# A change to a kernel

A Trainium2 kernel in Tile. Each change is traced through the code before it is run; then its result is given, and at the end why.

## The inputs

From the reference program:

~~~python
D_MODEL = 1024
BATCH = 1
SEQ = 512
DEPTH = 2
GRID_W = 64
CTX_LEN = 256
HEAD_DIM = 64
N_HEADS = D_MODEL // HEAD_DIM
HEADS_A = N_HEADS // 2
HEADS_B = N_HEADS - HEADS_A
GQA_GROUP = 4
KV_A = HEADS_A // GQA_GROUP
KV_B = HEADS_B // GQA_GROUP
WINDOW = 128
Q_BLOCK = 128
HEADS_C = D_MODEL // (2 * HEAD_DIM)
FFN_HIDDEN = ((8 * D_MODEL // 3 + 255) // 256) * 256
ROPE_THETA = 10000.0
EPS = 1e-6
NEG_INF = -1e30
N_EVEN = (DEPTH + 1) // 2
N_ODD = DEPTH // 2
EVEN_IN = (HEADS_A + 2 * KV_A + HEADS_B + 2 * KV_B) * HEAD_DIM
EVEN_OUT = (HEADS_A + HEADS_B) * HEAD_DIM
ODD_IN = 3 * 2 * HEADS_C * HEAD_DIM
ODD_OUT = HEADS_C * 2 * HEAD_DIM
kernel_name = "hybrid_dit_window_axial_diff_prefix"
_drawn_inputs = setup_inputs
def setup_inputs(seed: int = 0) -> dict:
    key = jax.random.key(seed)
    ks = jax.random.split(key, 26)
    f32 = jnp.float32
    def nrm(k, shape, s):
        return jax.random.normal(k, shape, f32) * s
    def gain(k, shape):
        return 1.0 + 0.02 * jax.random.normal(k, shape, f32)
    D, F, d = D_MODEL, FFN_HIDDEN, HEAD_DIM
    return {
        "x": nrm(ks[0], (BATCH, SEQ, D), 1.0),
        "c": nrm(ks[1], (BATCH, D), 1.0),
        "ctx": nrm(ks[2], (BATCH, CTX_LEN, D), 1.0),
        "c_ctx": nrm(ks[3], (D,), 1.0),
        "mod_w": nrm(ks[4], (DEPTH, D, 6 * D), 0.5 * D ** -0.5),
        "mod_b": nrm(ks[5], (DEPTH, 6 * D), 0.02),
        "norm_mix_w": gain(ks[6], (DEPTH, D)),
        "norm_ffn_w": gain(ks[7], (DEPTH, D)),
        "ev_w_in": nrm(ks[8], (N_EVEN, D, EVEN_IN), D ** -0.5),
        "ev_w_out": nrm(ks[9], (N_EVEN, EVEN_OUT, D), EVEN_OUT ** -0.5),
        "ev_qn_a": gain(ks[10], (N_EVEN, d)),
        "ev_kn_a": gain(ks[11], (N_EVEN, d)),
        "ev_qn_b": gain(ks[12], (N_EVEN, d)),
        "ev_kn_b": gain(ks[13], (N_EVEN, d)),
        "ev_sink_a": nrm(ks[14], (N_EVEN, HEADS_A), 0.5),
        "od_w_in": nrm(ks[15], (N_ODD, D, ODD_IN), D ** -0.5),
        "od_w_out": nrm(ks[16], (N_ODD, ODD_OUT, D), ODD_OUT ** -0.5),
        "od_qn": gain(ks[17], (N_ODD, d)),
        "od_kn": gain(ks[18], (N_ODD, d)),
        "od_lq1": nrm(ks[19], (N_ODD, d), 0.1),
        "od_lk1": nrm(ks[20], (N_ODD, d), 0.1),
        "od_lq2": nrm(ks[21], (N_ODD, d), 0.1),
        "od_lk2": nrm(ks[22], (N_ODD, d), 0.1),
        "od_subln": gain(ks[23], (N_ODD, 2 * d)),
        "ffn_w_in": nrm(ks[24], (DEPTH, D, 2 * F), D ** -0.5),
        "ffn_w_out": nrm(ks[25], (DEPTH, F, D), F ** -0.5),
    }
def setup_inputs(seed=0):
    import zlib
    import numpy as np
    out = dict(_drawn_inputs(seed))
    spreads = {}
    factors = {'norm_mix_w': 8.0,
     'norm_ffn_w': 6.625,
     'ev_qn_a': 8.0,
     'ev_kn_a': 8.0,
     'ev_qn_b': 8.0,
     'ev_kn_b': 8.0,
     'ev_sink_a': 8.0,
     'od_qn': 8.0,
     'od_kn': 8.0,
     'od_lq1': 8.0,
     'od_lk1': 8.0,
     'od_lq2': 37.516,
     'od_lk2': 8.0,
     'od_subln': 197.35}
    for name, (base, spread) in spreads.items():
        noise = np.random.default_rng([zlib.crc32(name.encode()), seed]).standard_normal(out[name].shape)
        drawn = base * np.exp(spread * noise) if base else spread * noise
        out[name] = __import__('jax').numpy.asarray(drawn.astype(out[name].dtype))
    for name, factor in factors.items():
        out[name] = (out[name] * factor).astype(out[name].dtype)
    return out
~~~

## The kernel

This version passes the check below. Parts that the changes do not touch are left out, as marked.

~~~python
import math
from contextlib import ExitStack
import numpy as np
import concourse.bass as bass
import concourse.tile as tile
from concourse import mybir
from concourse._compat import with_exitstack
F32 = mybir.dt.float32
F32R = mybir.dt.float32r
BF16 = mybir.dt.bfloat16
AF = mybir.ActivationFunctionType
ALU = mybir.AluOpType
AX = mybir.AxisListType
AP = bass.AP
P = 128
D = 1024
KT = D // P
SEQ = 512
CTX = 256
NT = (SEQ + CTX) // P
NTX = SEQ // P
TOK = SEQ + CTX
HD = 64
FFN = 2816
NF = FFN // P
# ... lines 26 to 29 left out
CTX_FIRST = (4, 5, 0, 1, 2, 3)
# ... lines 31 to 40 left out
    return AP(ap.tensor, ap.offset + step, dims[:-1] + [[2 * step, n // 2], [-step, 2]])
def bc(ap, pos, n):
    dims = [list(d) for d in ap.ap]
    return AP(ap.tensor, ap.offset, dims[:pos] + [[0, n]] + dims[pos:])
def dram_rows(ap, n=P):
    return AP(ap.tensor, ap.offset, [[0, n]] + [list(d) for d in ap.ap])
@with_exitstack
def backbone(es: ExitStack, tc: tile.TileContext, x, c, ctx, c_ctx, mod_w, mod_b, norm_mix_w, norm_ffn_w,
             ev_w_in, ev_w_out, ev_qn_a, ev_kn_a, ev_qn_b, ev_kn_b, ev_sink_a,
             od_w_in, od_w_out, od_qn, od_kn, od_lq1, od_lk1, od_lq2, od_lk2, od_subln,
             ffn_w_in, ffn_w_out, consts, masks, rope, out):
    nc = tc.nc
    PSUM = bass.MemoryType.PSUM
# ... lines 54 to 62 stand in the diff
        marks[ins.ins.engine] = ins.ins
        return ins
    def behind_marks():
        stack = ExitStack()
        for ins in marks.values():
            stack.enter_context(tc.issue_after(ins))
        return stack
    def phase_pool(name, side="left"):
        return tc.tile_pool(name=name, bufs=1, side=side, reuse_waits="tile")
    class Pool:
        def __init__(self, name, side="left"):
            self.cm = phase_pool(name, side)
            self.pool = self.cm.__enter__()
        def close(self):
            self.cm.__exit__(None, None, None)
    def raw_tile(shape, name):
        return keep.tile(shape, F32, name=name, tag="raw", bufs=2)
    def acc_tile(name, n=512, one=None):
        if one is None:
            one = turn["acc"] = 1 - turn["acc"]
        return p_1.tile([P, 512], F32, name=name, tag=f"acc{one}")[:, :n]
    def tr_tile(name, shape, dt=F32, one=None):
        if one is None:
            one = turn["tr"] = 1 - turn["tr"]
        return p_1.tile(shape, dt, name=name, tag=f"tr{one}")
    def f32(ap):
        return ap.bitcast(F32)
# ... lines 90 to 92 left out
    rows = start.pool.tile([48, P], F32, name="rows")
    nc.scalar.dma_start(rows[0:8, :], c.rearrange("o (k p) -> (o k) p", p=P))
    nc.scalar.dma_start(rows[8:16, :], c_ctx.rearrange("(k p) -> k p", p=P))
    nc.scalar.dma_start(rows[16:32, :], norm_mix_w.rearrange("l (k p) -> (l k) p", p=P))
    nc.scalar.dma_start(rows[32:48, :], norm_ffn_w.rearrange("l (k p) -> (l k) p", p=P))
# ... lines 98 to 101 left out
    nc.scalar.copy(identr, ident)
    identb = cp.tile([P, P], BF16, name="identb")
    nc.scalar.copy(identb, ident)
# ... lines 105 to 107 left out
    nc.scalar.copy(maskb, mk)
    neghalf = cp.tile([P, 8], F32, name="neghalf")
    nc.gpsimd.memset(neghalf, -0.5)
    nc.scalar.activation(rows[0:16, :], rows[0:16, :], AF.Silu)
    pcol = tr_tile("pcol", [P, 48])
    nc.tensor.transpose(pcol, rows, ident[0:48, 0:48])
    cols = cp.tile([P, 48], F32, name="cols")
    nc.vector.tensor_copy(cols, pcol)
    pb = tr_tile("pb", [P, 96])
    nc.tensor.transpose(pb, brows, ident[0:96, 0:96])
    bcol = cp.tile([P, 2, 6, KT], F32, name="bcol")
    nc.vector.tensor_copy(bcol.rearrange("p l j k -> p (l j k)"), pb)
    s_pad = cp.tile([P, KT, 32], F32, name="s_pad")
    nc.gpsimd.memset(s_pad, 0.0)
    nc.vector.tensor_copy(s_pad[:, :, 0:2], cols[:, 0:16].rearrange("p (i k) -> p k i", i=2))
# ... lines 123 to 128 left out
    modc = [cp.tile([P, 6, KT, 2], F32, name=f"modc{l}") for l in range(2)]
    aff = [cp.tile([P, 2, KT, 2], F32, name=f"aff{l}") for l in range(2)]
    def mod_chunk(l, part, n, new_tile, pool, bank, wide=None, room=("modr", 1)):
        width, pieces = 256, 2
        c0 = part * D + n * width
        ps = p_1.tile([P, width], F32, name="mod", tag=bank) if wide is None else \
            wide.tile([P, 1024], F32, name="mod", tag="sc")[:, :width]
        kp = KT // pieces
        ws = []
        for pc in range(pieces):
# ... lines 139 to 141 left out
            ws.append(w)
        for i, k in enumerate([*range(kp, KT), *range(kp)]):
            j = i % 4
            nc.tensor.matmul(ps[32 * j:32 * j + 32, :], s_pad[:, k, :], ws[k // kp][:, k % kp, :],
                             start=i < 4, stop=i >= 4, tile_position=(0, 32 * j))
        r = pool.tile([P, width], F32, name="modr", tag=room[0], bufs=room[1])
        nc.scalar.copy(r, ps)
        nb = width // P
        k0, k1 = n * nb, (n + 1) * nb
        pt = p_1.tile([P, nb, P], F32, name="modcol", tag=bank)
        for b in range(nb):
            nc.tensor.transpose(pt[:, b, :], r[:, b * P:(b + 1) * P], ident)
        sums = small.tile([P, nb, 2], F32, name="modsum", tag="modsum", bufs=2)
        nc.vector.tensor_reduce(sums, pt.rearrange("p b (j c) -> p b c j", j=4)[:, :, 0:2, :], AX.X, ALU.add)
        add_mod(l, part, k0, k1, sums, 2)
    def mod_chunks_by_pool(chunks, pool):
        width = 256
        all_accs = []
        for l, part, n, streams in chunks:
            c0 = part * D + n * width
            accs = [pool.tile([P, width], F32, name="ma", tag="ma", bufs=4) for _ in range(streams)]
            for pc in range(2):
# ... lines 164 to 166 left out
                for i, acc in reversed(list(enumerate(accs))):
                    pr = pool.tile([P, 4, width], F32, name="modp", tag="mp", bufs=1) if i else w
                    for k in range(4):
                        kk = 8 * i + 4 * pc + k
                        nc.scalar.activation(pr[:, k], w[:, k], AF.Copy, scale=cols[:, kk:kk + 1])
# ... lines 172 to 177 left out
            all_accs.extend(accs)
        ps = tr_tile("modrow", [P, width])
        for j, acc in enumerate(all_accs):
# ... lines 181 to 185 left out
        ps = tr_tile("modcol", [P, 2, m])
# ... lines 187 to 201 left out
    def gate_row(l, part, i, pool, bank=None):
        ps = tr_tile("gps", [KT, P])
        nc.tensor.transpose(ps, modc[l][:, part, :, i], ident)
        row = small.tile([KT, P], F32, name="grow", tag="grow", bufs=2)
        nc.vector.tensor_copy(row, ps)
        mem = dram.tile([KT, P], F32, name="gmem", tag="gmem", bufs=2)
        nc.sync.dma_start(mem, row)
        g = pool.tile([P, D], F32, name=f"g{i}", tag=f"g{i}")
        nc.sync.dma_start(g, dram_rows(mem.rearrange("k p -> (k p)")))
        return g
# ... lines 212 to 222 left out
    def norm_steps(t, xt, l, f, pool, tags=(("nh", 2), ("nhc", 2)), room=None):
# ... lines 224 to 232 left out
        hi, lo = tile_T(0, t), tile_T(1, t)
        for g in range(2):
            pt = tr_tile("npt", [P, 4, P])
# ... lines 236 to 248 left out
        for _ in norm_steps(*args, **kw):
# ... lines 250 to 256 left out
    def unit(pool, views, shape, bufs, name, sub=None, new_tile=raw_tile):
        raw = new_tile(shape, name + "r")
        for dst, src in views(raw):
            nc.sync.dma_start(dst, src)
        if callable(pool):
            hi, lo = pool(shape)
        else:
            p_hi, p_lo = pool if isinstance(pool, tuple) else (pool, pool)
            hi = p_hi.tile(shape, F32R, name=name + "h", tag="whi", bufs=bufs)
            lo = p_lo.tile(shape, F32R, name=name + "l", tag="wlo", bufs=bufs)
# ... lines 267 to 356 left out
    def residual(xt, ps, g, n, pool=None, eng=nc.vector, rb=2):
# ... lines 358 to 360 left out
    def split(pool, src, shape, tag, bufs):
        hi = pool.tile(shape, F32R, name=tag + "h", tag=tag + "h", bufs=bufs)
        lo = pool.tile(shape, F32R, name=tag + "l", tag=tag + "l", bufs=bufs)
# ... lines 364 to 366 left out
    def weights0(b, wp, sub, new_tile=raw_tile):
        qc, kc, vc = ((b * 256, 512 + 64 * b, 640 + 64 * b) if b < 2 else
                      (768 + (b - 2) * 256, 1280 + 64 * (b - 2), 1408 + 64 * (b - 2)))
        ws = []
# ... lines 371 to 379 left out
    def in_proj0(b, ws, tabs, wp, st, qp):
# ... lines 381 to 386 left out
        for t in CTX_FIRST:
# ... lines 388 to 403 left out
            def late(t=t, qd=qd, kd=kd):
                pt = tr_tile("qpt", [P, 4, P], F32R)
# ... lines 406 to 417 left out
    def attend0(b, t, state, o_t, sink, negsink, mp):
# ... lines 419 to 438 left out
        for hp in range(2):
# ... lines 440 to 442 left out
            for hh in range(2):
                sc = p_sc.tile([P, 1024], F32, name="sc", tag="sc")
# ... lines 445 to 463 left out
                es_ = small.tile([P, 2], F32, name="es", tag="es")
# ... lines 465 to 470 left out
        for kc in range(nk):
            pt = tr_tile("ppt", [P, 4, P], one=kc % 2)
# ... lines 473 to 511 left out
    def in_proj1(h, tabs, wp, st, wh, qp):
        wc, tb = tabs
        ws = []
# ... lines 515 to 526 left out
        for t in CTX_FIRST:
# ... lines 528 to 548 left out
            def late(t=t, nq=nq, qd=qd if nq else None, kd=kd):
                if nq:
                    pt = tr_tile("qpt", [P, 2, 2, P], F32R)
# ... lines 552 to 566 left out
    def attend1(h, t, state, o_t, nlam, subln, mp):
# ... lines 568 to 571 left out
        for a in range(2):
            sc = p_sc.tile([P, 1024], F32, name="sc", tag="sc")
# ... lines 574 to 590 left out
        for g0, m in ((0, 4), (4, 2)):
            pt = tr_tile("ppt", [P, 4, P])
# ... lines 593 to 614 left out
    class OutProj:
        def __init__(self, l, units, o_t, xs):
            self.l, self.units, self.ws, self.o_t, self.xs, self.g = l, units, [], o_t, xs, {}
# ... lines 618 to 623 left out
        def operand(self, t, k0=0, k1=KT):
# ... lines 625 to 630 left out
            while k0 < k1:
                m = min(4, k1 - k0)
                pt = tr_tile("opt", [P, 4, P])[:, :m]
# ... lines 634 to 639 left out
            if k1 == KT:
                self.xs[t] = load_x(t, True)
        def some(self, ps, t, n, ks, first, last):
            ohi, olo = tile_T(0, t), tile_T(1, t)
            for k in ks:
                a, b = (z[:, n * 512:(n + 1) * 512] for z in self.ws[k])
                nc.tensor.matmul(ps, ohi[:, k, :], a, start=k == first, stop=False)
                nc.tensor.matmul(ps, ohi[:, k, :], b, start=False, stop=False)
                self.at = nc.tensor.matmul(ps, olo[:, k, :], a, start=False, stop=k == last)
        def begin(self, t, n, bank, ks=range(KT)):
            ps = acc_tile("ops", one=bank)
            self.some(ps, t, n, ks, ks[0], None)
            return ps
        def end(self, ps, t, n, ks, pool=None, add=nc.vector):
            self.some(ps, t, n, ks, None, ks[-1])
            residual(self.xs[t], ps, self.g[0 if t < NTX else 1], n, pool, add, 1)
        def sum(self, t, n, bank=None, pool=None, add=nc.vector, ks=range(KT)):
            ps = acc_tile("ops", one=bank)
            self.some(ps, t, n, ks, ks[0], ks[-1])
            residual(self.xs[t], ps, self.g[0 if t < NTX else 1], n, pool, add, 1)
        def sums(self, t, bank=None, pool=None, add=nc.vector, order=(range(KT), range(KT))):
            for n in range(2):
                self.sum(t, n, bank, pool, add, order[n])
        def last_sums(self, t):
            ohi, olo = tile_T(0, t), tile_T(1, t)
            ps = p_sc.tile([P, 1024], F32, name="ops", tag="sc")
            for k in range(KT):
                for x, j, q in ((ohi, 0, 0), (ohi, 1, 1), (olo, 0, 2)):
                    for n in range(2):
                        c = slice(n * 512, (n + 1) * 512)
                        nc.tensor.matmul(ps[:, c], x[:, k, :], self.ws[k][j][:, c],
                                         start=k == 0 and q == 0, stop=k == KT - 1 and q == 2)
            for n in range(2):
                residual(self.xs[t], ps[:, n * 512:(n + 1) * 512], self.g[0 if t < NTX else 1], n)
    def ffn(l, xs, ntok, wp, fp, done, mods=()):
        n_tok = ntok * P
        segs = [(0, SEQ)] + ([(SEQ, TOK)] if ntok > NTX else [])
        first_segs = segs if ntok > NTX else [(0, SEQ // 2), (SEQ // 2, SEQ)]
        g = None
        wo, hid = [], []
        for p in range(NF // 2):
            def w_in(c0, name):
                res = []
                for u in range(2):
                    def views(raw, u=u):
                        yield raw, ffn_w_in[l, u * 512:(u + 1) * 512, c0:c0 + 256].rearrange(
                            "(j p) n -> p j n", p=P)
                    res.append(unit(wp[0].pool, views, [P, 4, 256], 4, name))
                return res
            wg, wu = w_in(p * 256, "wg"), w_in(FFN + p * 256, "wu")
            for j in range(2):
                def views(raw, j=j):
                    yield raw, ffn_w_out[l, (2 * p + j) * P:(2 * p + j + 1) * P, :]
                wo.append(unit(wp[1].pool, views, [P, D], 4, "wd"))
            def half(j, w, ps, sgs):
                for sg in sgs:
                    for k in range(KT):
                        whi, wlo = (z[:, k % 4, j * P:(j + 1) * P] for z in w[k // 4])
                        for a, b, q in ((whi, 0, 0), (whi, 1, 1), (wlo, 0, 2)):
                            for s0, s1 in sg:
                                nc.tensor.matmul(ps[:, s0:s1], a, cols_T(b, s0, s1)[:, k, :],
                                                 start=k == 0 and q == 0, stop=k == KT - 1 and q == 2)
            def places():
                if ntok > NTX:
                    return [p_sc.tile([P, 1024], F32, name=name, tag="sc")[:, :n_tok] for name in ("pg", "pu")]
                both = p_sc.tile([P, 1024], F32, name="pgu", tag="sc")
                return both[:, :SEQ], both[:, SEQ:]
            ps = []
            if p == 0 and ntok == NTX:
                ps = [places() for j in range(2)]
                for s in first_segs:
                    for j in range(2):
                        for w, z in zip((wg, wu), ps[j]):
                            half(j, w, z, [[s]])
            for j in range(2):
                if not (p == 0 and ntok == NTX):
                    ps.append(places())
                    if p == 0 and j == 0:
                        for s in first_segs:
                            for w, z in zip((wg, wu), ps[j]):
                                half(j, w, z, [[s]])
                    else:
                        for w, z in zip((wg, wu), ps[j]):
                            half(j, w, z, [segs])
                pg, pu = ps[j]
                sg = fp.tile([P, n_tok], F32, name="sg", tag="sg", bufs=1)
                nc.scalar.activation(sg, pg, AF.Silu)
                nc.vector.tensor_mul(pu, sg, pu)
                hid.append(split(fp, pu, [P, n_tok], "hd", 4))
            for i, mod in enumerate(mods[0] if p == 0 and mods else ()):
                mod_chunk(*mod, lambda shape, name: fp.tile(shape, F32, name=name, tag="mw", bufs=2), fp, f"tr{i % 2}", room=("ma", 4))
            if p and mods and mods[p]:
                mod_chunks_by_pool(mods[p], fp)
            if g is None:
                g = [gate_row(l, 5, i, fp) for i in range(2 if ntok > NTX else 1)]
            if p == NF // 2 - 2:
# ... lines 736 to 738 left out
            for t in CTX_FIRST[:ntok] if ntok > NTX else range(ntok):
                for n in range(2):
                    if whole and t == CTX_FIRST[0]:
                        ps = tr_tile("dps", [P, 512])
                    elif whole:
# ... lines 744 to 750 left out
                        nc.tensor.matmul(ps, hh, a, start=j == 0, stop=False)
                        nc.tensor.matmul(ps, hh, b, start=False, stop=False)
                        nc.tensor.matmul(ps, hl, a, start=False, stop=j == nj - 1)
                    residual(xs[t], ps, g[0 if t < NTX else 1], n)
                    if p == NF // 2 - 1:
                        done(t, n)
            wo, hid = [], []
    class Pinned:
        def __init__(self, eng):
            self.eng = eng
        def __getattr__(self, name):
            op = getattr(self.eng, name)
# ... lines 763 to 769 stand in the diff
        pe, dve, act, pool = (Pinned(e) for e in (nc.tensor, nc.vector, nc.scalar, nc.gpsimd))
        sub, add = ALU.subtract, ALU.add
        first_hid = [fp.tile([P, SEQ], F32R, name=f"hd{z}", tag=f"hd{z}", bufs=4) for z in "hl"]
        def load(f):
            raws = []
            for up in range(2):
                raw = fp.tile([P, KT, P], F32, name="wr", tag="wr", bufs=4)
                c0 = up * FFN + f * P
                nc.sync.dma_start(raw, wf[:, c0:c0 + P].rearrange("(j p) n -> p j n", p=P))
                raws.append((raw[:, :half], raw[:, half:]))
            return raws
        def block():
            return [new_blocks(z) for z in "hl"]
        def halves(raw, a=nc.scalar, v=nc.vector):
            hi, lo = block()
            a.copy(hi, raw)
            v.tensor_sub(lo, raw, f32(hi))
            return hi, lo
        def product(out, a, b, start=True, stop=True, eng=pe):
            for k in range(half):
                for x, y, q in ((a[0], b[0], 0), (a[0], b[1], 1), (a[1], b[0], 2)):
                    eng.matmul(out, x[:, k, :], y[:, k, :], start=start and k == 0 and q == 0,
                               stop=stop and k == half - 1 and q == 2)
        b11, b12, b21, b22 = ([hT[z][0][:, k * half:(k + 1) * half, c * cols:(c + 1) * cols] for z in range(2)]
# ... lines 794 to 806 stand in the diff
            yield
            v.tensor_sub(lo, pu, f32(hi))
            hid.append((hi, lo))
        def first_pair():
            ws, ps = [], []
            for f in range(2):
                ws.append([[halves(r) for r in raw] for raw in load(f)])
                ps.append(places())
            for c, bs in enumerate(((b11, b21), (b12, b22))):
# ... lines 816 to 822 stand in the diff
            nc.sync.dma_start(raw, ffn_w_out[l, f * P:(f + 1) * P, :])
            yield
            hi, lo = new_down("h"), new_down("l")
            act.copy(hi, raw)
            wd.append((hi, lo))
            for c in range(2):
                yield
                s = slice(c * 512, (c + 1) * 512)
                dve.tensor_sub(lo[:, s], raw[:, s], f32(hi[:, s]))
        def group(t, n, keep):
            turn["sum"] = (turn["sum"] + 1) % 4
            ps = p_1.tile([P, 512], F32, name="dps", tag=("acc0", "tr0", "acc1", "tr1")[turn["sum"]])
            for j in range(2):
                down_part(ps, hid[j], wd[j], t, n, j == 0, j == 1)
            acc = xs[t][:, n * 512:(n + 1) * 512]
            if keep:
                act.copy(acc, ps)
            yield
            if not keep:
                dve.tensor_add(acc, acc, ps)
# ... lines 843 to 848 left out
        def end(gen):
            for _ in gen:
                pass
        class Context:
            def terms(self):
                self.t1, self.t2, self.t3 = (room() for room in rooms)
                f1, f2 = (raw_tile([P, half, cols], f"tf{i}") for i in range(2))
                f3, f4 = (fp.tile([P, half, cols], F32, name=f"tf{i}", tag="wr", bufs=4) for i in (2, 3))
                for eng, t, terms in ((pool, f3, ((b22[0], b12[0], sub), (None, b22[1], add), (None, b12[1], sub))),
                                      (dve, f1, ((b12[0], b11[0], sub), (None, b12[1], add), (None, b11[1], sub))),
                                      (dve, f2, ((b22[0], f1, sub), (None, b22[1], add))),
                                      (dve, f4, ((b21[0], f2, sub), (None, b21[1], add)))):
                    for a, b, op in terms:
                        eng.tensor_tensor(t, t if a is None else f32(a), f32(b), op)
                self.raws = (f2, f1, f3)
                self.f4 = f4
            def split(self):
                for t, raw in zip((self.t2, self.t1, self.t3), self.raws):
                    act.copy(t[0], raw)
                    dve.tensor_sub(t[1], raw, f32(t[0]))
            def split_last(self):
                self.t4 = b12
# ... lines 871 to 883 stand in the diff
            def sums2(self):
                self.r2 = self.combine(self.r1, self.a11, sub)
            def sums3(self):
# ... lines 887 to 1004 stand in the diff
        ps2 = plain(w2)
        tt.terms()
# ... lines 1007 to 1067 stand in the diff
                done(t, n)
    class Pairs:
        def __init__(self):
            self.new = self.last = None
        def push(self, gen):
            self.flush()
            self.new, self.last = gen, self.new
            next(gen)
            if self.last:
                next(self.last)
        def step(self):
            next(self.new)
            self.flush()
        def flush(self):
            for _ in self.last or ():
                pass
            self.last = None
        def end(self):
            self.flush()
            for _ in self.new:
                pass
    class Staggered:
        def __init__(self):
            self.last = ()
        def push(self, gen):
            next(gen)
            self.flush()
            self.last = gen
        def flush(self):
            for _ in self.last:
                pass
            self.last = ()
    def start_tile(shape, name):
        return start.pool.tile(shape, F32, name=name, tag="mw", bufs=6)
    def start_mod(n):
        for part in range(2):
            mod_chunk(0, part, n, raw_tile if n == 3 and part == 0 else start_tile, start.pool, f"acc{part}", p_sc)
    wp = Pool("mw0", "right")
    xs = {t: load_x(t) for t in CTX_FIRST[:2]}
    start_mod(0)
    start_mod(1)
    xs.update({t: load_x(t) for t in CTX_FIRST[2:]})
    xT = start.pool.tile([P, KT, TOK], F32, name="xT")
    for t in CTX_FIRST:
        h = start.pool.tile([P, D], F32, name="nh", tag="nh", bufs=2)
        ss = small.tile([P, 1], F32, name="nss", tag="nss")
        nc.scalar.activation(h, xs[t], AF.Square, accum_out=ss)
        nc.vector.tensor_scalar(h, xs[t], rsqrt(ss, 1, 1.0 / D, "n"), None, ALU.mult)
        for g in range(2):
            pt = tr_tile("npt", [P, 4, P])
            for k in range(4):
                nc.tensor.transpose(pt[:, k, :], h[:, (4 * g + k) * P:(4 * g + k + 1) * P], ident)
            nc.scalar.copy(xT[:, 4 * g:4 * g + 4, t * P:(t + 1) * P], pt)
    start_mod(2)
    start_mod(3)
    for k in range(KT):
        for i, (s0, s1) in ((1, (SEQ, TOK)), (0, (0, SEQ))):
            nc.vector.tensor_scalar(xT[:, k, s0:s1], xT[:, k, s0:s1], aff[0][:, 0, k, i:i + 1],
                                    modc[0][:, 0, k, i:i + 1], ALU.mult, ALU.add)
        for s0, s1, ks in ((SEQ, TOK, slice(k - 1, k + 1)), (0, SEQ, slice(k, k + 1))):
            if s0 == 0 or k % 2:
                hi, lo = (cols_T(j, s0, s1)[:, ks, :] for j in range(2))
                nc.scalar.copy(hi, xT[:, ks, s0:s1])
                (nc.gpsimd if s0 else nc.vector).tensor_sub(lo, xT[:, ks, s0:s1], f32(hi))
    mods = [(0, part, n) for part in (2, 3, 4) for n in range(4)]
    ws = weights0(0, wp.pool, None, start_tile)
# ... lines 1134 to 1137 left out
    at = Pool("mix0")
# ... lines 1139 to 1144 left out
    proj = in_proj0(0, ws, tabs, wq.pool, even.pool, wq.pool)
    state = next(proj)
    for _ in proj:
        pass
    o_t = [keep.tile([P, KT, P], F32, name=f"o{t}", tag="xo", bufs=6) for t in range(NT)]
    att = Pairs()
    for b in range(4):
        order = CTX_FIRST if b < 3 else tuple(range(NT))
        att.push(attend0(b, order[0], state, o_t, sink, negsink, at.pool))
        proj = None
        if b < 3:
            if b == 1:
                tables0(1, tabs, wp.pool)
            ws = weights0(b + 1, wp.pool, nc.gpsimd.tensor_sub)
            proj = in_proj0(b + 1, ws, tabs, wq.pool, (even if b % 2 else odd).pool, (wq if b % 2 else odd).pool)
            nxt = next(proj)
        if b == 3:
# ... lines 1162 to 1165 left out
            ws = [Pool("w0u", "right"), Pool("w0d", "right")]
            opa = Pool("opa")
            xs = [None] * NT
            oproj = OutProj(0, out_units([z.pool for z in ws], ev_w_out), o_t, xs)
            oproj.gates(2, opa.pool, 0)
        for t in order:
            for hp in range(2):
                if hp == 1:
                    att.step()
                elif t != order[0]:
# ... lines 1176 to 1180 left out
                if b == 3 and hp == 0 and t == 2:
                    room = [z[:, 0] for z in ctx_room([P, 1, KT, P], F32, "nroom")]
# ... lines 1183 to 1209 left out
    for t in range(3, NT):
        norm_hT(t, xs[t], 0, 1, op.pool)
    op.close()
    fp = Pool("ffn0")
    def done0(t, n):
        if n == 0:
            return
        if t < NTX:
            nc.sync.dma_start(out[0, t * P:(t + 1) * P, :], xs[t])
        norm_hT(t, xs[t], 1, 0, fp.pool, (("mw", 2), ("mp", 1)))
    rest = [(1, part, n, 2 if part < 2 else 1) for part in range(6) for n in range(4)]
    mods = [[(0, 5, n) for n in range(4)]]
    for n in MODS1:
        mods.append(rest[:n])
        rest = rest[n:]
    ffn(0, xs, NT, ws, fp.pool, done0, mods)
    ws[1].close()
    ws[0].close()
# ... lines 1228 to 1234 left out
    fp.close()
    woe = Pool("woe")
    at = Pool("mix1")
# ... lines 1238 to 1243 left out
    def stream():
        for h in range(8):
            proj = in_proj1(h, tabs, wp.pool, states[(7 - h) % 3].pool, wh, at.pool)
            state[h] = next(proj)
            yield from proj
    tiles = stream()
    emitted = 0
    def emit(n):
        nonlocal emitted
        while emitted < min(n, 8 * NT):
            next(tiles)
            emitted += 1
    emit(NT)
    xs = [None] * NTX
    early = []
    def in_ctx_room(shape):
        if not early:
            early.extend(ctx_room([P, 2, D], F32R, "woc"))
        both = early.pop(0)
# ... lines 1263 to 1266 left out
    def units1():
        subs = (by_pieces, by_pieces, by_pieces, by_pieces, None, nc.gpsimd.tensor_sub, None, nc.gpsimd.tensor_sub)
        for k in range(KT):
            def views(raw, k=k):
                yield raw, od_w_out[0, k * P:(k + 1) * P, :]
            yield unit(out_pool(k), views, [P, D], 2 if k < 2 else 4, "wo", subs[k])
    oproj = OutProj(1, units1(), o_t, xs)
    def norm1(t):
        norm_hT(t, xs[t], 1, 1, opa.pool, tags=(("nh", 2), ("nhc", 2)))
    for h in range(8):
        for t in range(NTX):
# ... lines 1278 to 1280 left out
            if h == 6 and t == 3:
                oproj.operand(0, 0, 7)
                ps = oproj.begin(0, 0, 0, range(4))
                with tc.issue_after(oproj.at.ins):
                    next(tiles)
            if h == 7 and t == 0:
# ... lines 1287 to 1292 left out
                w1.append(Pool("w1u", "right"))
# ... lines 1294 to 1296 left out
                with tc.high_priority(-1000):
                    oproj.some(ps, 0, 0, range(4, 7), None, None)
            if h == 7 and t == 1:
                oproj.operand(0, 7, KT)
                oproj.operand(1, 0, 7)
                with tc.high_priority(-1000):
                    oproj.end(ps, 0, 0, [7], opa.pool, nc.gpsimd)
            if h == 7 and t == 2:
                oproj.operand(1, 7, KT)
# ... lines 1306 to 1310 left out
    oproj.operand(2, 7, KT)
    oproj.operand(3)
    norm1(0)
    oproj.sums(1, 0, opa.pool, nc.gpsimd)
    norm1(1)
    oproj.sums(2, 0, opa.pool, nc.gpsimd)
    norm1(2)
    oproj.sums(3, None, None, nc.vector, (range(KT), [4, 5, 6, 7, 0, 1, 2, 3]))
    norm1(3)
    opa.close()
    states[0].close()
    at.close()
    woe.close()
    w1.pop().close()
# ... lines 1325 to 1330 stand in the diff
                rooms.extend(ctx_room([P, 2, KT // 2, SEQ // 2], F32R, "tc"))
# ... lines 1332 to 1342 stand in the diff
def _constants():
    k = np.zeros((P, C_N), np.float32)
    p = np.arange(P)
    k[:, C_ID:C_ID + P] = np.eye(P)
    k[:, C_S2] = p % 32 == 0
    k[:, C_S2 + 1] = p % 32 == 1
    k[:, C_ONE:C_ONE + P] = 1.0
    k[:, C_S4:] = p[:, None] == 32 * np.arange(4)
    t = np.arange(SEQ)
    nf = HD // 4
    inv = np.float32(THETA) ** (-np.arange(nf, dtype=np.float32) / np.float32(nf))
    ang = np.concatenate([(t // GRID_W).astype(np.float32)[:, None] * inv,
                          (t % GRID_W).astype(np.float32)[:, None] * inv], axis=-1).astype(np.float32)
    cos, sin = np.cos(ang), np.sin(ang)
    r = np.empty((SEQ, 2, HD), np.float32)
# ... lines 1358 to 1369 left out
_OUTS = [((1, SEQ, D), "float32")]
def kernel(**inputs):
# ... lines 1372 to 1378 left out
    for name in _INS:
        a = np.ascontiguousarray(inputs[name])
        arrays[f"in_{name}_dram"] = a
        args.append(nc.dram_tensor(f"in_{name}_dram", a.shape, _mybir.dt.from_np(a.dtype), kind="ExternalInput").ap())
    for i, (shape, dtype) in enumerate(_OUTS):
        dt = _mybir.dt.from_np(np.dtype(dtype))
        args.append(nc.dram_tensor(f"out_{i}_dram", shape, dt, kind="ExternalOutput").ap())
# ... lines 1386 to 1390 left out
~~~

## The check

Each version is built for the chip and then run in the instruction-level simulator with its race detector on. The run must end, and the outputs must be finite and agree with the reference within bounds. A version can fail by a data race, a semaphore race, a deadlock, NaN or inf, wrong values, a read of memory that it has not written, or a refusal by the build. The simulator fills memory that was never written with NaN and refuses most reads of bytes that still belong to an earlier tile. Tile gives a tile its slot at its first write; tiles of one tag take their slots in the order in which the code first writes them, while other ready work may be reordered; a deadlock over slots is found when the kernel is built. The race detector takes semaphore waits and drains, with what follows from them, as order. Queue order serves between TensorE's matmuls and transposes, except in the row-tile case below; on another engine it does not order a compute instruction's write after an earlier compute instruction's read, whatever the distance. It also counts as data races, when nothing orders them, two engines on one PSUM bank and 32-partition quadrant, reads included; two matmuls from different row tiles of one tiling mode into one bank and quadrant; and two Pool instructions in which different Q7 cores both read or both write the same 16 partitions, the cores being counted from each operand's start partition. A wait on an engine's compute instruction covers its earlier compute instructions. Most reads of SBUF or PSUM bytes last written under another tensor's name are refused, padding included.

## Change 1, to the kernel above

~~~diff
--- before.py
+++ after.py
@@ -54,9 +54,10 @@
     cp = es.enter_context(tc.tile_pool(name="cp", bufs=1))
     keep = es.enter_context(tc.tile_pool(name="keep", bufs=1))
     small = es.enter_context(tc.tile_pool(name="small", bufs=6))
-    p_sc = es.enter_context(tc.tile_pool(name="p_sc", bufs=2, space=PSUM))
     dram = es.enter_context(tc.tile_pool(name="dram", bufs=1, space=bass.MemoryType.DRAM))
     p_1 = es.enter_context(tc.tile_pool(name="p_1", bufs=1, space=PSUM))
+    sc_pool = tc.tile_pool(name="p_sc", bufs=2, space=PSUM, reuse_waits="tile")
+    p_sc = sc_pool.__enter__()
     turn = {"acc": 0, "tr": 0, "sum": 0}
     marks = {}
     def mark(ins):
@@ -763,7 +764,7 @@
             def issue(*args, **kw):
                 return tc.keep_in_program_order(op(*args, **kw))
             return issue
-    def ffn_by_blocks(l, xs, new_blocks, new_down, fp, rooms, done):
+    def ffn_by_blocks(l, xs, p_fb, new_blocks, new_down, fp, rooms, done):
         half = KT // 2
         cols = SEQ // 2
         wf = ffn_w_in[l]
@@ -794,13 +795,12 @@
                               for k in range(2) for c in range(2))
         rows = [[hT[z][0][:, k * half:(k + 1) * half, :SEQ] for z in range(2)] for k in range(2)]
         def places():
-            ps = p_sc.tile([P, 1024], F32, name="pgu", tag="sc")
-            return ps, ps.rearrange("p (r c) -> p r c", c=cols)
+            return [p_fb.tile([P, SEQ], F32, name=n, tag=n) for n in ("pu", "pg")]
         def hidden(ps, a=nc.scalar, v=nc.vector, tiles=None):
             sg = fp.tile([P, SEQ], F32, name="sg", tag="sg", bufs=1)
-            a.activation(sg, ps[:, SEQ:], AF.Silu)
+            a.activation(sg, ps[1], AF.Silu)
             yield
-            pu = ps[:, :SEQ]
+            pu = ps[0]
             hi, lo = tiles or [fp.tile([P, SEQ], F32R, name=f"hd{z}", tag=f"hd{z}", bufs=4) for z in "hl"]
             v.tensor_mul(pu, sg, pu)
             a.copy(hi, pu)
@@ -816,7 +816,8 @@
                 for f in range(2):
                     for up in range(2):
                         for k in range(2):
-                            product(ps[f][1][:, (0 if up else 2) + c], ws[f][up][k], bs[k], k == 0, k == 1, nc.tensor)
+                            product(ps[f][0 if up else 1][:, c * cols:(c + 1) * cols], ws[f][up][k], bs[k],
+                                    k == 0, k == 1, nc.tensor)
             return ps
         def down(f):
             raw = raw_tile([P, D], "wdr")
@@ -871,13 +872,15 @@
                 act.copy(b12[0], self.f4)
                 dve.tensor_sub(b12[1], self.f4, f32(b12[0]))
         tt = Context()
+        todo, made = [], []
         class Weights:
             def __init__(self, f):
                 (self.a11, self.a12), (self.a21, self.a22) = load(f)
-                self.w = []
+                self.w = [None] * 7
             def combine(self, a, b, op):
                 r = fp.tile([P, half, P], F32, name="ws", tag="ws", bufs=4)
-                pool.tensor_tensor(r, a, b, op)
+                for k in range(0, half, 2):
+                    pool.tensor_tensor(r[:, k:k + 2], a[:, k:k + 2], b[:, k:k + 2], op)
                 return r
             def sums1(self):
                 self.r1 = self.combine(self.a21, self.a22, add)
@@ -887,118 +890,153 @@
                 self.r3 = self.combine(self.a11, self.a21, sub)
             def sums4(self):
                 self.r4 = self.combine(self.a12, self.r2, sub)
-            def hi(self):
-                name, eng = (("a11", dve), ("r2", pool), ("r1", pool), ("r3", dve), ("a12", dve),
-                             ("a22", dve), ("r4", dve))[len(self.w)]
-                raw = getattr(self, name)
-                hi, lo = block()
-                act.copy(hi, raw)
-                self.w.append((hi, lo, raw, eng))
-            def lo(self, i):
-                hi, lo, raw, eng = self.w[i]
-                eng.tensor_sub(lo, raw, f32(hi))
-        def by_blocks(w, nxt, after, dn, groups, last):
-            ps, z = places()
-            e, b, a, c = (z[:, i] for i in range(4))
-            q, u, v, ww = (fp.tile([P, cols], F32, name=n, tag=n, bufs=1) for n in "quvw")
-            gen = iter(groups)
-            open_group = []
-            def sum_group():
-                g = next(gen, None)
-                if g is not None:
-                    next(g)
-                    open_group.append(g)
-            def add_group():
-                if open_group:
-                    end(open_group.pop())
-            def hi():
-                if nxt:
-                    nxt.hi()
-            def lo(i):
-                if nxt:
-                    nxt.lo(i)
-            product(a, w.w[0], b11)
-            if nxt:
-                nxt.sums3()
+        def hi():
+            if todo:
+                w, i = todo.pop(0)
+                raw = getattr(w, ("a11", "r2", "r1", "r3", "a12", "a22", "r4")[i])
+                w.w[i] = block()
+                act.copy(w.w[i][0], raw)
+                made.append((w.w[i], raw, i in (1, 2)))
+        def lo():
+            if made:
+                (h, t), raw, by_pool = made.pop(0)
+                if by_pool:
+                    for k in range(0, half, 2):
+                        pool.tensor_sub(t[:, k:k + 2], raw[:, k:k + 2], f32(h)[:, k:k + 2])
+                else:
+                    dve.tensor_sub(t, raw, f32(h))
+        class Tile:
+            def __init__(self, w, four=None):
+                self.w = w.w
+                self.ps = places()
+                (self.e, self.b), (self.a, self.c) = ((p[:, :cols], p[:, cols:]) for p in self.ps)
+                self.q, self.u, self.v, self.s = four or [fp.tile([P, cols], F32, name=n, tag=n, bufs=1) for n in "quvw"]
+            def product(self, i):
+                out = (self.a, self.b, self.c, self.e, self.a, self.e, self.c)[i]
+                product(out, self.w[i], (b11, tt.t2, tt.t1, tt.t3, b21, tt.t4, b22)[i])
+            def after(self, i):
+                e, b, a, c = self.e, self.b, self.a, self.c
+                if i == 0:
+                    act.copy(self.q, a)
+                elif i == 1:
+                    dve.tensor_add(self.u, b, self.q)
+                elif i == 2:
+                    dve.tensor_add(self.v, c, self.u)
+                elif i == 3:
+                    dve.tensor_add(b, e, self.v)
+                    dve.tensor_add(self.s, e, self.u)
+                elif i == 4:
+                    dve.tensor_add(a, a, self.q)
+                elif i == 5:
+                    dve.tensor_add(e, e, self.s)
+                else:
+                    dve.tensor_add(c, c, self.v)
+                    self.rest = hidden(self.ps, act, dve)
+                    next(self.rest)
+        def by_blocks(w, nxt, after, dn, groups, last, early):
+            t = Tile(w)
+            t.product(0)
+            nxt.sums3()
             hi()
             if last:
-                next(last)
-            yield
-            product(b, w.w[1], tt.t2)
-            act.copy(q, a)
+                next(last.rest)
+            t.product(1)
+            t.after(0)
             if last:
-                end(last)
-            lo(0)
+                end(last.rest)
+            lo()
             hi()
-            lo(1)
-            yield
-            product(c, w.w[2], tt.t1)
-            dve.tensor_add(u, b, q)
+            lo()
+            next(groups[0])
+            t.after(1)
             hi()
-            lo(2)
-            yield
-            sum_group()
-            dve.tensor_add(v, c, u)
+            lo()
+            t.product(2)
+            end(groups[0])
             hi()
-            lo(3)
             next(dn)
-            yield
-            product(e, w.w[3], tt.t3)
-            add_group()
+            t.product(3)
+            t.after(2)
+            lo()
+            nxt.sums4()
+            next(groups[1])
+            t.after(3)
             next(dn)
-            if nxt:
-                nxt.sums4()
-            yield
-            sum_group()
-            dve.tensor_add(b, e, v)
-            dve.tensor_add(ww, e, u)
             hi()
-            yield
-            product(a, w.w[4], b21)
-            add_group()
+            t.product(4)
+            end(groups[1])
             end(dn)
-            if after:
-                after.sums1()
-            yield
-            sum_group()
-            dve.tensor_add(a, a, q)
-            lo(4)
+            after.sums1()
+            if early:
+                after.sums2()
+            next(groups[2])
+            t.after(4)
+            lo()
             hi()
-            yield
-            product(e, w.w[5], tt.t4)
-            add_group()
-            lo(5)
-            if after:
+            t.product(5)
+            end(groups[2])
+            lo()
+            if not early:
                 after.sums2()
-            yield
-            product(c, w.w[6], b22)
-            dve.tensor_add(e, e, ww)
+            t.product(6)
+            t.after(5)
             hi()
-            lo(6)
-            yield
-            sum_group()
-            dve.tensor_add(c, c, v)
-            rest = hidden(ps, act, dve)
-            next(rest)
-            yield
-            add_group()
-            yield rest
+            lo()
+            next(groups[3])
+            t.after(6)
+            end(groups[3])
+            return t
+        def last_two(wa, wb, dns, last):
+            four = fp.tile([P, 4, cols], F32, name="quvw", tag="wr", bufs=4)
+            a, b = Tile(wa), Tile(wb, [four[:, i] for i in range(4)])
+            order = [(a, 0), (a, 1), (b, 0), (a, 2), (a, 3), (b, 1), (a, 4), (b, 2), (a, 5), (a, 6),
+                     (b, 3), (b, 4), (b, 5), (b, 6)]
+            for n, (t, i) in enumerate(order):
+                t.product(i)
+                if n == 0:
+                    next(last.rest)
+                    wb.sums3()
+                else:
+                    pt, pi = order[n - 1]
+                    pt.after(pi)
+                if n == 1:
+                    end(last.rest)
+                    wb.sums4()
+                lo()
+                hi()
+                if n in (3, 5):
+                    next(dns[0])
+                if n == 7:
+                    end(dns[0])
+                if n in (6, 8):
+                    next(dns[1])
+                if n == 9:
+                    end(dns[1])
+                if n == 11:
+                    next(a.rest)
+                if n == 12:
+                    end(a.rest)
+                if n in (4, 10):
+                    resumed(n // 6)
+            b.after(6)
+            next(b.rest)
+            end(b.rest)
         hid, wd = [], []
         first = first_pair()
         w2 = [[halves(r, act, dve) for r in raw] for raw in load(2)]
-        end(hidden(first[0][0], act, dve, first_hid))
+        end(hidden(first[0], act, dve, first_hid))
         for t in range(NTX):
             nc.sync.dma_start(out[0, t * P:(t + 1) * P, :], xs[t])
         downs = [down(0), down(1)]
         for d in downs:
             next(d)
         w3 = [[halves(r, act, dve) for r in raw] for raw in load(3)]
-        end(hidden(first[1][0], act, dve))
+        end(hidden(first[1], act, dve))
         def plain(ws):
-            ps, _ = places()
+            ps = places()
             for up in range(2):
                 for k in range(2):
-                    product(ps[:, (0 if up else SEQ):][:, :SEQ], ws[up][k], rows[k], k == 0, k == 1)
+                    product(ps[0 if up else 1], ws[up][k], rows[k], k == 0, k == 1)
             return ps
         for d in downs:
             end(d)
@@ -1007,61 +1045,74 @@
         pending = [(t, n) for t in range(NTX) for n in range(2)]
         for t, n in pending[:4]:
             end(group(t, n, True))
-        nxt = Weights(4)
-        after = Weights(5)
+        w4 = Weights(4)
+        w5 = Weights(5)
+        todo.extend((w4, i) for i in range(7))
         end(hidden(ps2, act, dve))
         tt.split()
         ps3 = plain(w3)
-        nxt.sums1()
-        nxt.sums2()
-        nxt.sums3()
+        w4.sums1()
+        w4.sums2()
+        w4.sums3()
         for i in range(5):
-            nxt.hi()
-            nxt.lo(i)
-        nxt.sums4()
+            hi()
+            lo()
+        w4.sums4()
         downs = [down(2), down(3)]
         for d in downs:
             end(d)
-        for t, n in pending[4:]:
-            end(group(t, n, True))
+        rest = hidden(ps3, act, dve)
+        next(rest)
+        end(group(*pending[4], True))
         tt.split_last()
-        end(hidden(ps3, act, dve))
-        for i in range(5, 7):
-            nxt.hi()
-            nxt.lo(i)
-        after.sums1()
-        after.sums2()
+        end(group(*pending[5], True))
+        next(rest)
+        hi()
+        lo()
+        end(group(*pending[6], True))
+        end(rest)
+        hi()
+        lo()
+        end(group(*pending[7], True))
+        w5.sums1()
+        w5.sums2()
         del hid[:2], wd[:2]
         last = None
-        g = None
         def resumed(t):
             xr = raw_tile([P, D], "xr")
             nc.sync.dma_start(xr, out[0, t * P:(t + 1) * P, :])
             dve.tensor_mul(xs[t], xs[t], g)
             dve.tensor_add(xs[t], xs[t], xr)
-        for f in range(4, NF):
-            w, nxt = nxt, after
-            after = Weights(f + 2) if f + 2 < NF else None
+        w, nxt = w4, w5
+        for f in range(4, NF - 2):
+            after = Weights(f + 2)
+            if f < NF - 3:
+                todo.extend((nxt, i) for i in range(7))
+            else:
+                todo.extend(((nxt, 0), (nxt, 1), (after, 0), (nxt, 2), (nxt, 3), (after, 1), (nxt, 4), (after, 2),
+                             (nxt, 5), (nxt, 6), (after, 3), (after, 4), (after, 5), (after, 6)))
             d = down(f)
             next(d)
-            some = [] if f >= NF - 2 else [group(*tn, False) for tn in pending[f % 2 * 4:f % 2 * 4 + 4]]
-            if f == NF - 4:
-                g = gate_row(l, 5, 0, fp)
-            for i, rest in enumerate(by_blocks(w, nxt, after, d, some, last)):
-                if f >= NF - 2 and i in (4, 8):
-                    resumed((f - NF + 2) * 2 + (i == 8))
-            last = rest
-            if f % 2 and f < NF - 1:
+            some = [group(*tn, False) for tn in pending[f % 2 * 4:f % 2 * 4 + 4]]
+            last = by_blocks(w, nxt, after, d, some, last, f == NF - 3)
+            w, nxt = nxt, after
+            if f % 2:
                 del hid[:2], wd[:2]
-        end(last)
+        g = gate_row(l, 5, 0, fp)
+        dns = [down(NF - 2), down(NF - 1)]
+        for d in dns:
+            next(d)
+        last_two(w, nxt, dns, last)
+        resumed(2)
+        resumed(3)
         for half_ in range(2):
-            todo = pending[half_ * 4:half_ * 4 + 4]
+            four = pending[half_ * 4:half_ * 4 + 4]
             open_ = [p_1.tile([P, 512], F32, name="dps", tag=("acc0", "tr0", "acc1", "tr1")[i]) for i in range(4)]
             if half_ == 0:
-                for ps, (t, n) in zip(open_, todo):
+                for ps, (t, n) in zip(open_, four):
                     for j in range(3):
                         down_part(ps, hid[j], wd[j], t, n, j == 0, False)
-            for ps, (t, n) in zip(open_, todo):
+            for ps, (t, n) in zip(open_, four):
                 for j in range(3 * (half_ == 0), 4):
                     down_part(ps, hid[j], wd[j], t, n, j == 0, j == 3)
                 residual(xs[t], ps, g, n)
@@ -1325,6 +1376,8 @@
     blocks = Pool("w1b", "right")
     downs = Pool("w1d", "right")
     fp = Pool("ffn1")
+    sc_pool.__exit__(None, None, None)
+    fb_pool = tc.tile_pool(name="p_fb", bufs=2, space=PSUM, reuse_waits="tile")
     def new_room(j):
         if j < 2:
             if not rooms:
@@ -1332,11 +1385,12 @@
             return rooms[j][:, 0], rooms[j][:, 1]
         return [keep.tile([P, KT // 2, SEQ // 2], F32R, name=f"t3{z}", tag="xo", bufs=6) for z in "hl"]
     rooms = []
-    ffn_by_blocks(1, xs, lambda z: blocks.pool.tile([P, KT // 2, P], F32R, name="wb" + z, tag="wb" + z, bufs=9),
+    ffn_by_blocks(1, xs, fb_pool.__enter__(), lambda z: blocks.pool.tile([P, KT // 2, P], F32R, name="wb" + z, tag="wb" + z, bufs=9),
                   lambda z: downs.pool.tile([P, D], F32R, name="wd" + z, tag="wd" + z, bufs=4), fp.pool,
                   [lambda j=j: new_room(j) for j in range(3)],
                   lambda t, n: nc.sync.dma_start(out[0, t * P:(t + 1) * P, n * 512:(n + 1) * 512],
                                                  xs[t][:, n * 512:(n + 1) * 512]))
+    fb_pool.__exit__(None, None, None)
     fp.close()
     downs.close()
     blocks.close()
~~~

### Trace

1. The diff, hunk by hunk.
 - `p_sc` becomes a hand-entered PSUM pool, opened after `p_1`.
 - `ffn_by_blocks` gains the parameter `p_fb`.
 - `places()` returns two [128,512] tiles, tags `pu` and `pg`; `hidden` and `product` index them.
 - `combine` and the Pool `lo` are cut into k pairs. The queues `todo` and `made` replace `Weights.hi/lo`.
 - `by_blocks` becomes straight code over class `Tile`; `last_two` interleaves blocks 20 and 21 and puts `quvw` in tag `wr`.
 - The prologue, main loop and tail are reordered; `todo` in the tail is renamed `four`.
 - The caller exits `sc_pool`, then enters and exits `p_fb`.

2. PSUM space. `p_sc` holds 2 × 4 KiB = 4 banks, and `p_1` has tags acc0, acc1, tr0, tr1 = 4 banks. After `sc_pool.__exit__`, `p_fb` takes 2 tags × 2 bufs × 2 KiB = 4 banks. Among PSUM pools `p_sc` was opened last, so its exit is last in, first out. The Trainium skill (PSUM page) gives 8 banks of 2 KiB, and each matmul output of 256 or 512 columns stays in one. This closes.

3. Does the split break accumulation groups? In `Tile`, `e,b` share the `pu` bank and `a,c` the `pg` bank. Products are issued one whole group after another, so no two groups of one bank are open together; a start clears bits, not data. In `plain` and `first_pair` each group also finishes its k=0,1 before the next. This closes.

4. `wb` slots, bufs 9, at f=4. Before the loop `todo` holds (w4,0..6); five `hi()` calls plus two empty it. In `by_blocks` the hi calls are: #1 after product 0 (8 live), #2 after product 1 (9), #3 needs product 0 done, #4 product 1, #5 product 2, #6 product 3, #7 product 4. Each needed product is already issued. The seven lo calls each find an entry in `made`. This closes for f=4..18.

5. `ws`, bufs 4, in the loop. `nxt` has r1,r2 from before and makes r3,r4. `after.sums1()` takes r1's slot: r1 is read by hi#3/lo#3, both earlier. `after.r2` takes r2's slot, read by hi#2/lo#2 and sums4, earlier too. At f=19 the interleaved list gives hi: 20:0, 20:1, 21:0, 20:2, 20:3, 21:1, 20:4. Block 20's r1 is hi#4/lo#4, still before `after.sums1()`, and 21:1 is hi#6, after the early `sums2`. This closes.

6. `hid` and `wd`. After f=19, `hid` is [18] and `wd` is [18,19]. `end(last.rest)` adds 19, and then 20 and 21 follow. The `dns` append at n=3 and n=6 in order. The tail's j=0..3 indices match.

7. `four` in tag `wr`. Blocks 20 and 21 hold four raws. The first write is `act.copy(self.q, a)` of (b,0), emitted at n=3. Block 20's last raw reader is lo of a22 (20:5), emitted at n=2. The slot is free without later work; this closes.

8. Tag `raw` in `last_two`. `raw_tile` is `keep.tile(shape, F32, name=name, tag="raw", bufs=2)`. Before the call, `for d in dns: next(d)` runs each generator to its first yield, so both slots hold down-weight rows 20 and 21. Reads of dns[0]'s raw: `act.copy(hi, raw)` at n=3, `dve.tensor_sub` of c=0 at n=5, c=1 at n=7 (`end(dns[0])`). dns[1]: copy at n=6, subs at n=8 and n=9.

9. Who else asks for that tag in between? `if n in (4, 10): resumed(n // 6)` gives `resumed(0)` at n=4. It calls `raw_tile([P, D], "xr")`, a third tile, whose first write is the `nc.sync.dma_start(xr, ...)`. The slot can come only from dns[0]'s or dns[1]'s raw, and their last reads are emitted at n=7 and n=9.

10. Can the scheduler run those reads first? `resumed` then emits `dve.tensor_add(xs[t], xs[t], xr)`. `dve` is `Pinned(nc.vector)`, whose calls go through `tc.keep_in_program_order(...)`. So the DVE subs of n=5 and n=7 must follow the add of n=4. Chain: the add needs the xr DMA; the DMA needs a `raw` slot; the slot needs the n=5 and n=7 subs (or the n=8 and n=9 ones); those stand behind the add. That is a cycle. The removed code called `resumed` at step 4 with only one down raw open, and at step 8 after `end(dn)`, so it had the second slot free.

11. `ws` at n=1: `wb.sums4()` needs a fifth result slot while 20.r4, 21.r1, 21.r2 and 21.r3 are live. 20.r4 frees at `lo` of 20:6 (DVE, n=3). 21.r1 frees at `lo` of 21:2 on Pool (n=1), pinned behind sums4. The low block of 20:6 is first written after that of 21:2 in code order, and 21:2's waits behind sums4 on Pool. A second cycle appears here, resting on first writes of one tag keeping code order.

12. Remaining places. `resumed(1)` at n=10 comes after `end(dns[1])` at n=9. `g` is set before `last_two`, and the closure reads it then. The `pu`/`pg` slots for `b` are first written at n=2, after `end(last.rest)` at n=1. These close.

13. Weighing: the cycle of step 10 uses printed lines only (bufs=2, pinned DVE, n=4 before 7) and holds on every schedule; step 11 adds another. Both are slot waits, which would be met while the kernel is built, before any value is computed. The forecast is a deadlock.

Verdict before the run: it deadlocks (chance of passing: 4 in 100).

### Result

The version deadlocked.

~~~text
DeadlockException: Deadlock detected!
Tile xr_18555 (needed by I-18556, InstDMACopy from kernel.py::1083) is waiting for a slot of tag 'raw' of pool 'keep' (bufs=2); all of that tag's slots are held by wdr_18444, wdr_18446.
Tile ws_18493 (needed by I-18494, InstTensorTensor from kernel.py::765) is waiting for a slot of tag 'ws' (without tag= or offset=, a tile's tag is its name) of pool 'ffn1' (bufs=4); all of that tag's slots are held by ws_18345, ws_18375, ws_18378, ws_18473.
If the tiles on a line above must be live at the same time, raise bufs= for their tag or give some of them another tag.
  line 1440, in kernel: with _tile.TileContext(nc, schedule_with_timeline_sim=True) as tc:
~~~

## Trying a fix

Steps 8 to 11 found both waits: `xr_18555` needs a `raw` slot that `wdr_18444` and `wdr_18446` hold (bufs=2), and `ws_18493`, 21.r4, needs a fifth `ws` slot (bufs=4). The repair here emits the releasing reads before each new tile.

~~~diff
--- before.py
+++ after.py
@@ -1002,6 +1002,7 @@
                 if n == 1:
                     end(last.rest)
+                lo()
+                if n == 1:
                     wb.sums4()
-                lo()
                 hi()
                 if n in (3, 5):
@@ -1017,6 +1018,6 @@
                 if n == 12:
                     end(a.rest)
-                if n in (4, 10):
-                    resumed(n // 6)
+                if n in (8, 10):
+                    resumed(n // 10)
             b.after(6)
             next(b.rest)
~~~

At n=1 the Pool `lo` of 21:2 now precedes `wb.sums4()` and frees 21.r1; 21.r4 is first needed by `hi` at n=6. `resumed(0)` at n=8 follows `end(dns[0])` at n=7, and `resumed(1)` follows `end(dns[1])` at n=9. No tile or byte is added, and the `wb`, `wr`, `hd` and PSUM counts still close. The remaining risk is a race that the build's deadlock hid. Chance of passing: 84 in 100.

The patched version passed the check.

The run confirms that with both moves the version builds and passes the check; neither hunk was tested alone, and the patched version was not run on a chip. The patch cures both slot cycles. It keeps the interleaving of blocks 20 and 21, and gives up only the early place of two calls: `resumed(0)` comes four steps later, and `wb.sums4()` comes behind the Pool `lo` of the same step.

## Why change 1 failed

A tile gets its slot at its first write, so whatever frees that slot must not stand behind the new tile's own user on an engine kept in program order. The rule for slots comes from the check's text, the order from `tc.keep_in_program_order` in `Pinned`. The second cycle also needs the rule that tiles of one tag are first written in code order. Before the change, at most one down weight was open when `resumed` ran, and `nxt.sums4()` came only after the low halves of the same block's r1 and of the previous block's r4.

On a chip. The build stops while the instructions are being ordered, so no program exists and nothing reaches a chip.

The trace in hindsight. The forecast was right. Steps 8 to 11 decided it, on printed lines and, in step 11, on the stated order of first writes in a tag; the message shows four holders of `ws` but not the reason. One detail of step 12 is false: at n=2 only block 21's `pg` is first written, by (b,0); its `pu` is first written at n=5, by (b,1). Both come after n=1, so its conclusion stands. The patched version has neither cycle: `sums4` follows `lo` at n=1, and `resumed(0)` at n=8 follows `end(dns[0])`.

To carry over. When two loop iterations are interleaved on engines kept in program order, recount each tag's live tiles at every step, and check that what frees a slot does not itself wait, through pinned engine order, data or the order of first writes in a tag, for the instruction that needs the slot.
